# Layer-start, router and closing-scatter rescheduling: one weight residue moved to Pool, router Newton step rewritten, layer-0 transposes reordered, last scatter split

A Trainium2 kernel in raw Bass, reviewed for correctness before it was run.

## The reference

~~~python
import math
import jax, jax.numpy as jnp
from jax import lax
import numpy as np
D_MODEL = 1024
BATCH = 1
SEQ = 256
DEPTH = 2
CHUNK = 128
A_GROUPS = 4
A_GROUP_DIM = 128
A_WIDTH = A_GROUPS * A_GROUP_DIM
B_HEADS = 4
B_HEAD_DIM = 128
B_WIDTH = B_HEADS * B_HEAD_DIM
B_ROT = B_HEAD_DIM // 4
IDX_HEADS = 4
IDX_DIM = 64
IDX_ROT = IDX_DIM // 4
TOPK_MAX = 256
Q_BLOCK = 128
C_WIDTH = 512
CONV_WIDTH = 3
N_BRANCH = 3
D_IN = 2 * A_WIDTH + 3 * B_WIDTH + IDX_HEADS * IDX_DIM + IDX_DIM + IDX_HEADS + 3 * C_WIDTH + N_BRANCH * D_MODEL
N_GROUPS = 4
EXP_PER_GROUP = 8
N_EXPERTS = N_GROUPS * EXP_PER_GROUP
TOP_K_EXP = 2
D_FF_EXPERT = 512
MOE_BLOCK = 128
ROPE_THETA = 500000.0
EPS = 1e-6
NEG = -1e30
kernel_name = "hybrid_gmlp_dsa_shortconv_hiermoe"
def rms_norm(x, g):
    xf = x.astype(jnp.float32)
    y = xf * lax.rsqrt(jnp.mean(xf * xf, axis=-1, keepdims=True) + EPS)
    return (y * g.astype(jnp.float32)).astype(x.dtype)
def layer_norm_noaffine(x):
    xf = x.astype(jnp.float32)
    mu = jnp.mean(xf, axis=-1, keepdims=True)
    var = jnp.mean(jnp.square(xf - mu), axis=-1, keepdims=True)
    return ((xf - mu) * lax.rsqrt(var + EPS)).astype(x.dtype)
def partial_rope(x, positions, rot_dim):
    half = rot_dim // 2
    inv_freq = jnp.float32(ROPE_THETA) ** (-jnp.arange(half, dtype=jnp.float32) * 2.0 / rot_dim)
    ang = positions.astype(jnp.float32)[..., None] * inv_freq
    cos = jnp.cos(ang)[:, :, None, :].astype(x.dtype)
    sin = jnp.sin(ang)[:, :, None, :].astype(x.dtype)
    x1 = x[..., :half]
    x2 = x[..., half:rot_dim]
    rest = x[..., rot_dim:]
    return jnp.concatenate([x1 * cos - x2 * sin, x1 * sin + x2 * cos, rest], axis=-1)
def gmlp_spatial(u, v, ws, bs):
    bsz, s, _ = u.shape
    n = s // CHUNK
    u = jax.nn.gelu(u)
    v = layer_norm_noaffine(jax.nn.gelu(v))
    vc = v.reshape(bsz, n, CHUNK, A_GROUPS, A_GROUP_DIM)
    causal = jnp.tril(jnp.ones((CHUNK, CHUNK), dtype=bool))
    wsm = jnp.where(causal[None], ws, jnp.zeros_like(ws))
    vm = jnp.einsum('gts,bnsgc->bntgc', wsm, vc) + bs.T[None, None, :, :, None]
    return u * vm.reshape(bsz, s, A_WIDTH)
def dsa_attention(q, k, v, qi, ki, wi, positions):
    bsz, s, _ = q.shape
    nblk = s // Q_BLOCK
    n_sel = min(TOPK_MAX, s // 4)
    q = partial_rope(q.reshape(bsz, s, B_HEADS, B_HEAD_DIM), positions, B_ROT)
    k = partial_rope(k.reshape(bsz, s, B_HEADS, B_HEAD_DIM), positions, B_ROT)
    v = v.reshape(bsz, s, B_HEADS, B_HEAD_DIM)
    qi = partial_rope(qi.reshape(bsz, s, IDX_HEADS, IDX_DIM), positions, IDX_ROT)
    ki = partial_rope(ki.reshape(bsz, s, 1, IDX_DIM), positions, IDX_ROT)[:, :, 0]
    wi = wi * (IDX_HEADS ** -0.5)
    key_pos = jnp.arange(s, dtype=jnp.int32)
    def to_blocks(a):
        return a.reshape(bsz, nblk, Q_BLOCK, *a.shape[2:]).swapaxes(0, 1)
    def block(args):
        qb, qib, wib, blk = args
        t = blk * Q_BLOCK + jnp.arange(Q_BLOCK, dtype=jnp.int32)
        rel = jax.nn.relu(jnp.einsum('bthd,bsd->bths', qib, ki).astype(jnp.float32) * (IDX_DIM ** -0.5))
        score = jnp.einsum('bths,bth->bts', rel, wib.astype(jnp.float32))
        causal = key_pos[None, :] <= t[:, None]
        score = jnp.where(causal[None], score, NEG)
        _, sel = lax.top_k(score, n_sel)
        valid = sel <= t[None, :, None]
        kg = jax.vmap(lambda a, i: a[i])(k, sel)
        vg = jax.vmap(lambda a, i: a[i])(v, sel)
        logit = jnp.einsum('bthd,btkhd->bhtk', qb, kg).astype(jnp.float32) * (B_HEAD_DIM ** -0.5)
        logit = jnp.where(valid[:, None], logit, NEG)
        p = jax.nn.softmax(logit, axis=-1).astype(vg.dtype)
        return jnp.einsum('bhtk,btkhd->bthd', p, vg)
    out = lax.map(block, (to_blocks(q), to_blocks(qi), to_blocks(wi), jnp.arange(nblk, dtype=jnp.int32)))
    return out.swapaxes(0, 1).reshape(bsz, s, B_WIDTH)
def short_gated_conv(cb, cc, cx, conv_w):
    z = cc * cx
    s = z.shape[1]
    zp = jnp.pad(z, ((0, 0), (CONV_WIDTH - 1, 0), (0, 0)))
    y = conv_w[0] * zp[:, 0:s]
    for i in range(1, CONV_WIDTH):
        y = y + conv_w[i] * zp[:, i:i + s]
    return cb * y
def token_mixers(h, positions, w_in, ws, bs, conv_w, w_proj_a, w_proj_b, w_proj_c, w_out):
    bsz, s, _ = h.shape
    proj = h @ w_in
    sizes = [A_WIDTH, A_WIDTH, B_WIDTH, B_WIDTH, B_WIDTH, IDX_HEADS * IDX_DIM, IDX_DIM, IDX_HEADS,
             C_WIDTH, C_WIDTH, C_WIDTH, N_BRANCH * D_MODEL]
    cuts = [int(c) for c in np.cumsum(sizes)[:-1]]
    u, va, q, k, vb, qi, ki, wi, cb, cc, cx, gates = jnp.split(proj, cuts, axis=-1)
    ya = gmlp_spatial(u, va, ws, bs)
    yb = dsa_attention(q, k, vb, qi, ki, wi, positions)
    yc = short_gated_conv(cb, cc, cx, conv_w)
    g = jax.nn.sigmoid(gates.astype(jnp.float32)).astype(h.dtype).reshape(bsz, s, N_BRANCH, D_MODEL)
    merged = g[:, :, 0] * (ya @ w_proj_a) + g[:, :, 1] * (yb @ w_proj_b) + g[:, :, 2] * (yc @ w_proj_c)
    return merged @ w_out
def hier_moe(h, rg_w, rg_b, re_w, re_b, w_gate, w_up, w_down):
    bsz, s, d = h.shape
    t_tok = bsz * s
    xt = h.reshape(t_tok, d)
    glog = (xt @ rg_w + rg_b).astype(jnp.float32)
    gprob = jax.nn.softmax(glog, axis=-1)
    grp = jnp.argmax(glog, axis=-1).astype(jnp.int32)
    gw = jnp.take_along_axis(gprob, grp[:, None], axis=1)[:, 0]
    elog = (xt @ re_w + re_b).astype(jnp.float32).reshape(t_tok, N_GROUPS, EXP_PER_GROUP)
    el = jnp.take_along_axis(elog, grp[:, None, None], axis=1)[:, 0]
    tv, ti = lax.top_k(el, TOP_K_EXP)
    tw = jax.nn.softmax(tv, axis=-1) * gw[:, None]
    n_assign = t_tok * TOP_K_EXP
    eid = (grp[:, None] * EXP_PER_GROUP + ti).reshape(n_assign)
    wts = tw.reshape(n_assign)
    tok = jnp.repeat(jnp.arange(t_tok, dtype=jnp.int32), TOP_K_EXP)
    order = jnp.argsort(eid)
    eid_s, wts_s, tok_s = eid[order], wts[order], tok[order]
    counts = jnp.bincount(eid, length=N_EXPERTS)
    start = jnp.cumsum(counts) - counts
    padded = ((counts + MOE_BLOCK - 1) // MOE_BLOCK) * MOE_BLOCK
    pend = jnp.cumsum(padded)
    pstart = pend - padded
    dest = pstart[eid_s] + (jnp.arange(n_assign, dtype=jnp.int32) - start[eid_s])
    n_blocks = -(-n_assign // MOE_BLOCK) + N_EXPERTS
    n_rows = n_blocks * MOE_BLOCK
    buf_tok = jnp.zeros((n_rows,), jnp.int32).at[dest].set(tok_s)
    buf_w = jnp.zeros((n_rows,), jnp.float32).at[dest].set(wts_s)
    block_exp = jnp.minimum(jnp.searchsorted(pend, jnp.arange(n_blocks, dtype=jnp.int32) * MOE_BLOCK, side='right'),
                            N_EXPERTS - 1).astype(jnp.int32)
    def expert_block(args):
        tok_b, e = args
        xb = xt[tok_b]
        hid = jax.nn.silu(xb @ w_gate[e]) * (xb @ w_up[e])
        return hid @ w_down[e]
    yb = lax.map(expert_block, (buf_tok.reshape(n_blocks, MOE_BLOCK), block_exp))
    yb = yb.reshape(n_rows, d) * buf_w[:, None].astype(xt.dtype)
    out = jnp.zeros((t_tok, d), xt.dtype).at[buf_tok].add(yb)
    return out.reshape(bsz, s, d)
def setup_inputs(seed: int = 0) -> dict:
    key = jax.random.key(seed)
    ks = jax.random.split(key, 20)
    f32 = jnp.float32
    nrm = lambda k, shape, scale: jax.random.normal(k, shape, f32) * scale
    return {
        "x": nrm(ks[0], (BATCH, SEQ, D_MODEL), 1.0),
        "positions": jnp.broadcast_to(jnp.arange(SEQ, dtype=jnp.int32), (BATCH, SEQ)),
        "norm_mix_g": 1.0 + nrm(ks[1], (DEPTH, D_MODEL), 0.02),
        "norm_ffn_g": 1.0 + nrm(ks[2], (DEPTH, D_MODEL), 0.02),
        "norm_final_g": 1.0 + nrm(ks[3], (D_MODEL,), 0.02),
        "w_in": nrm(ks[4], (DEPTH, D_MODEL, D_IN), D_MODEL ** -0.5),
        "gmlp_ws": nrm(ks[5], (DEPTH, A_GROUPS, CHUNK, CHUNK), CHUNK ** -0.5),
        "gmlp_b": 1.0 + nrm(ks[6], (DEPTH, A_GROUPS, CHUNK), 0.02),
        "conv_w": nrm(ks[7], (DEPTH, CONV_WIDTH, C_WIDTH), CONV_WIDTH ** -0.5),
        "w_proj_a": nrm(ks[8], (DEPTH, A_WIDTH, D_MODEL), A_WIDTH ** -0.5),
        "w_proj_b": nrm(ks[9], (DEPTH, B_WIDTH, D_MODEL), B_WIDTH ** -0.5),
        "w_proj_c": nrm(ks[10], (DEPTH, C_WIDTH, D_MODEL), C_WIDTH ** -0.5),
        "w_out": nrm(ks[11], (DEPTH, D_MODEL, D_MODEL), D_MODEL ** -0.5),
        "router_group_w": nrm(ks[12], (DEPTH, D_MODEL, N_GROUPS), D_MODEL ** -0.5),
        "router_group_b": nrm(ks[13], (DEPTH, N_GROUPS), 0.01),
        "router_expert_w": nrm(ks[14], (DEPTH, D_MODEL, N_EXPERTS), D_MODEL ** -0.5),
        "router_expert_b": nrm(ks[15], (DEPTH, N_EXPERTS), 0.01),
        "expert_w_gate": nrm(ks[16], (DEPTH, N_EXPERTS, D_MODEL, D_FF_EXPERT), D_MODEL ** -0.5),
        "expert_w_up": nrm(ks[17], (DEPTH, N_EXPERTS, D_MODEL, D_FF_EXPERT), D_MODEL ** -0.5),
        "expert_w_down": nrm(ks[18], (DEPTH, N_EXPERTS, D_FF_EXPERT, D_MODEL), D_FF_EXPERT ** -0.5),
    }
def reference(x, positions, norm_mix_g, norm_ffn_g, norm_final_g, w_in, gmlp_ws, gmlp_b, conv_w,
              w_proj_a, w_proj_b, w_proj_c, w_out, router_group_w, router_group_b,
              router_expert_w, router_expert_b, expert_w_gate, expert_w_up, expert_w_down):
    for l in range(DEPTH):
        h = rms_norm(x, norm_mix_g[l])
        x = x + token_mixers(h, positions, w_in[l], gmlp_ws[l], gmlp_b[l], conv_w[l],
                             w_proj_a[l], w_proj_b[l], w_proj_c[l], w_out[l])
        h = rms_norm(x, norm_ffn_g[l])
        x = x + hier_moe(h, router_group_w[l], router_group_b[l], router_expert_w[l], router_expert_b[l],
                         expert_w_gate[l], expert_w_up[l], expert_w_down[l])
    return rms_norm(x, norm_final_g)
_drawn_inputs = setup_inputs
def setup_inputs(seed=0):
    import zlib
    import numpy as np
    out = dict(_drawn_inputs(seed))
    spreads = {}
    factors = {'norm_final_g': 3.0, 'gmlp_b': 3.575, 'router_group_b': 6.879, 'router_expert_b': 5.078}
    for name, (base, spread) in spreads.items():
        noise = np.random.default_rng([zlib.crc32(name.encode()), seed]).standard_normal(out[name].shape)
        drawn = base * np.exp(spread * noise) if base else spread * noise
        out[name] = __import__('jax').numpy.asarray(drawn.astype(out[name].dtype))
    for name, factor in factors.items():
        out[name] = (out[name] * factor).astype(out[name].dtype)
    return out
~~~

## The kernel before

This version passed the check below.

Parts that the change does not touch are left out, as marked.

~~~python
from contextlib import ExitStack
import numpy as np
import concourse.bass as bass
from concourse import mybir
P = 128
ALU = mybir.AluOpType
ACT = mybir.ActivationFunctionType
AX = mybir.AxisListType
F32 = mybir.dt.float32
F32R = mybir.dt.float32r
BF16 = mybir.dt.bfloat16
I32 = mybir.dt.int32
U32 = mybir.dt.uint32
ROPE_THETA = 500000.0
EPS = 1e-6
NEG = -1e30
TAKEN = -3e38
TWO_PI = 2.0 * np.pi
TWO_PI_HI = 6.28125
TWO_PI_MID = float(np.float32((TWO_PI - TWO_PI_HI) * 2**20 // 1 / 2**20))
TWO_PI_LO = TWO_PI - TWO_PI_HI - TWO_PI_MID
ROUND_MAGIC = 1.5 * 2.0**23
def build_trunk(nc, x_in, positions, norm_mix_g, norm_ffn_g, norm_final_g, w_in, gmlp_ws, gmlp_b, conv_w,
                w_proj_a, w_proj_b, w_proj_c, w_out, router_group_w, router_group_b,
                router_expert_w, router_expert_b, expert_w_gate, expert_w_up, expert_w_down, out):
    _, S, D = x_in.shape
    DEPTH, _, D_IN = w_in.shape
    NT = S // P
    KC = D // P
    HEADS, HD = 4, P
    WB = HEADS * HD
    IH, IDIM = 4, 64
    ROT = HD // 4 // 2
    IROT = IDIM // 4 // 2
    TOPK = min(256, S // 4)
    CONV = conv_w.shape[1]
    NG = router_group_w.shape[2]
    NE = router_expert_w.shape[2]
    EPG = NE // NG
    FF = expert_w_gate.shape[3]
    FC = FF // P
    BLK = 64
    QB = P // BLK
    PARTS = 3
    NORM_COLS = P + 2 * PARTS * QB
    TURNED = NORM_COLS + 2 * PARTS
    MAIN_PAIRS = NE // QB
    OVER_BLOCKS = (2 * S) // BLK
    TAB_BLOCKS = OVER_BLOCKS + QB
    MAX_PAIRS = MAIN_PAIRS + OVER_BLOCKS // QB
    assert (S, D, NT, KC, FC) == (256, 1024, 2, 8, 4) and TOPK % 8 == 0 and TOPK <= P
    LOGIT_SCALE = float(HD) ** -0.5
    IDX_SCALE = float(IDIM) ** -0.5
    IDX_W_SCALE = float(IH) ** -0.5
    N_ROUTE = NG + NE
    C_U, C_VA = 0, WB
    C_Q, C_K, C_V = 2 * WB, 3 * WB, 4 * WB
    C_QI = 5 * WB
    N_IDX = IH * IDIM + IDIM + IH
    C_CB = C_QI + N_IDX
    C_CC, C_CX = C_CB + WB, C_CB + 2 * WB
    C_GATE = C_CB + 3 * WB
    assert C_GATE + 3 * D == D_IN
    SLOTS = 20
    RING_SLOTS = 18
    HT_SLOT, LOW_SLOT = 18, 19
    FINAL_AT = 12
    FINAL_PIECES = ((0, 0, D), (1, 0, 512), (1, 512, D))
    SLOT = 2048
    GROUPS = [C_QI, C_Q, C_K, C_V, C_VA, C_U, C_CX, C_CC, C_CB]
    G_QI, G_Q, G_K, G_V, G_VA, G_U, G_CX, G_CC, G_CB = range(9)
    BRANCHES = (1, 2, 0)
# ... lines 73 to 78 left out
    STEPS = list(range(9))
# ... lines 80 to 82 left out
    RESULT = {step: n for n, step in enumerate(STEPS)}
    N_RESULTS = len(STEPS)
# ... lines 85 to 88 left out
    USES = []
# ... lines 90 to 92 left out
    USE = {use: i for i, use in enumerate(USES)}
    MIX_SLOTS = len(USES)
    HALF_USES = [i for i, (step, part) in enumerate(USES) if part == 0 and (token_major(step) or step in (out_of(0), out_of(1)))]
    PAIR_SLOTS = 6 * QB
    STAGES = 6
    RAW0, RAWS = 12, 6
    HIGH_AT = (2, 9, 10, 11)
    HIGHS = len(HIGH_AT)
    GATES_AT, MERGED_AT, EARLY_AT = 6, 8, 3
    FEWER_FROM = 30
# ... lines 103 to 112 left out
    RAW_USES = [sum(1 for i in range(MIX_SLOTS) if raw_slot(i) == s) for s in range(SLOTS)]
    MAIN_SLOTS = MAIN_PAIRS * PAIR_SLOTS
    SINGLES_TO, SINGLES_FROM = SLOTS + 2 * PAIR_SLOTS, MAIN_SLOTS - 2 * PAIR_SLOTS
# ... lines 116 to 125 left out
    GUEST = 4
    IN_RING = [n for n in range(MAIN_SLOTS) if n != GUEST and signals(n)]
    LOADS = [sum(1 for n in IN_RING if n % SLOTS == s) for s in range(SLOTS)]
    ARRIVAL = [(signalled(n) % SLOTS, sum(1 for m in IN_RING if m <= signalled(n) and m % SLOTS == signalled(n) % SLOTS))
# ... lines 130 to 132 left out
    LAST = MAIN_PAIRS - 1
    OVER_SLOTS = [pair_slot(LAST, p) for p in range(PAIR_SLOTS)]
# ... lines 135 to 137 left out
    DVE_MIX = 139
    MEMBER = -1024.0
    TRIG_READY = 11
    with ExitStack() as ctx:
        place = {}
        def sb(name, shape, dt=F32):
            place[name] = -(-nc.sbuf_base // 32) * 32, shape
            return ctx.enter_context(nc.sbuf_tensor(name, shape, dt))
# ... lines 146 to 148 left out
        def psum(name):
            return ctx.enter_context(nc.psum_tensor(name, [P, 2, 512], F32))
        def sem(name):
            return ctx.enter_context(nc.semaphore(name))
# ... lines 153 to 252 left out
        FFN_COLS = DEPTH * (KC + CONV * 4)
# ... lines 254 to 290 left out
        NBL = NE + TAB_BLOCKS
# ... lines 292 to 326 left out
        FIRST = {0: (sb("first_rows", [P, SLOT // 2]), 0),
# ... lines 328 to 411 left out
        diag_dve = sem("diag_dve")
        row_dve = sem("row_dve")
        layer_params = sem("layer_params")
        inv_dve = sem("inv_dve")
        causal_set = sem("causal_set")
        left_x = sem("left_x")
        rstd_dve = sem("rstd_dve")
        hT_dve = sem("hT_dve")
        low_dve = sem("low_dve")
        branch_low_dve = sem("branch_low_dve")
        merged_low_dve = sem("merged_low_dve")
        dve_out = sem("dve_out")
        idx_roped = sem("idx_roped")
        q_roped = sem("q_roped")
        k_roped = sem("k_roped")
        score_dve = sem("score_dve")
        exp_args = sem("exp_args")
        probs = sem("probs")
        v_normed = sem("v_normed")
# ... lines 431 to 468 left out
        def unit_slots(unit):
            return [2 * unit, 2 * unit + 1]
        def high_and_low(i):
            return [slot_parts[s][:, 0:words_of(i)] for s in (high_slot(i), raw_slot(i))]
        def mix_slot(i):
            return slot(raw_slot(i), words_of(i))
        def sync_program(sp):
            for t in range(NT):
                sp.dma_start(x[:, t, :], x_in[0, t * P:(t + 1) * P, :]).then_inc(x_landed[t], 16)
            for l in range(DEPTH):
                over = over_next if l else 0
# ... lines 480 to 539 left out
                UP_PIECES = ((0, SLOT // 2, tail_up_landed), (SLOT // 2, SLOT, None))
                DOWN_PIECES = ((0, SLOT // 2, tail_landed), (SLOT // 2, SLOT, None))
# ... lines 542 to 647 left out
                with sp.If(over_next > over):
                    with sp.Fori(0, nc.s_assert_within(over_next - over, 0, OVER_BLOCKS // QB)) as i:
                        experts = [sp.value_load(over_i[0:1, bass.ds(i * QB + j, 1)], min_val=0, max_val=NE - 1)
                                   for j in range(QB)]
                        for k in range(STAGES):
# ... lines 653 to 658 left out
                            for j in range(QB):
                                load_part(part_of(k, j), [l * NE + e for e in experts], OVER_SLOTS[part_of(k, j)])
            sp.wait_ge(pair_freed, (end - 1) * STAGES + 1)
            sp.dma_start(gfin, norm_final_g.rearrange("(a d) -> a d", a=1).to_broadcast([P, D])).then_inc(gfin_landed, 16)
            for i, (t, lo, hi) in enumerate(FINAL_PIECES):
# ... lines 664 to 666 left out
        def router_loads(sp, l, done):
            with nc.allow_non_contiguous_dma(reason="a few gains"):
                if l:
                    sp.wait_ge(x_added, done * 2 + 1)
                sp.dma_start(r_w[:, :, 0:NG], router_group_w.rearrange("l (c p) n -> l p c n", p=P)[l]).then_inc(router_landed, 16)
                sp.dma_start(r_w[:, :, NG:], router_expert_w.rearrange("l (c p) n -> l p c n", p=P)[l]).then_inc(router_landed, 16)
# ... lines 673 to 679 left out
        def pool_program(pool):
            gp = nc.gpsimd
            gp.memset(ones[:, :], 1.0).then_inc(ones_set, 1)
            gp.memset(ident[:, :], 0.0).then_inc(zeroed, 1)
            gp.memset(before[:, :], 0.0).then_inc(zeroed, 1)
            gp.memset(causal[:, :], 0.0).then_inc(zeroed, 1)
            gp.memset(cumA[:, :], 0.0)
            gp.memset(cumB[:, :], 0.0)
# ... lines 688 to 693 left out
            gp.iota(thresholds[:, :], pattern=[[BLK, S // BLK - 1]], base=BLK, channel_multiplier=0, allow_small_or_imprecise_dtypes=True)
            pool.wait_ge(zeroed, 3)
            gp.affine_select(out=ident[:, :], in_=ident[:, :], compare_op=ALU.not_equal, fill=1.0, base=0,
                             pattern=[[-1, P]], channel_multiplier=1).then_inc(consts, 1)
            gp.affine_select(out=before[:, :], in_=before[:, :], compare_op=ALU.is_ge, fill=1.0, base=0,
                             pattern=[[-1, P]], channel_multiplier=1).then_inc(consts, 1)
            gp.affine_select(out=causal[:, :], in_=causal[:, :], compare_op=ALU.is_ge, fill=NEG, base=P,
                             pattern=[[-1, S]], channel_multiplier=1).then_inc(consts, 1)
            for l in range(DEPTH):
                pool.wait_ge(wsT_act, l + 1)
                alone(pool)
                gp.affine_select(out=wsT[:, :, :], in_=wsT[:, :, :], compare_op=ALU.is_ge, fill=0.0, base=0,
                                 pattern=[[0, HEADS], [1, P]], channel_multiplier=-1).then_inc(tri_done, 1)
                def x_rest(t):
                    pool.wait_ge(mid_x, l * 4 + 2 + t + 1)
                    gp.tensor_tensor(x_part(x_low, 1, t), remains(t), x_part(x_mid, 1, t), ALU.subtract).then_inc(low_pool, 1)
                def x_behind_high(t):
                    pool.wait_ge(high_x, l * 4 + 2 + t + 1)
                    gp.tensor_tensor(remains(t), x_piece(1, t), x_part(x_high, 1, t), ALU.subtract).then_inc(left_x, 1)
                pool.wait_ge(low_lower, l * 2 + 1)
                x_behind_high(0)
                x_rest(0)
                pool.wait_ge(low_lower, l * 2 + 2)
                x_behind_high(1)
                x_rest(1)
        def scalar_program(act):
# ... lines 720 to 728 left out
            for l in range(DEPTH):
                over = over_next if l else 0
                start = over + l * MAIN_PAIRS
                def even_bank(ps, b, dst, gain):
                    for c in range(2):
                        ins = sc.activation(dst[:, 2 * b + c, :], ps[:, b % 2, c * S:(c + 1) * S], ACT.Copy,
                                            scale=gain[:, 2 * b + c:2 * b + c + 1])
                    ins.then_inc(hT_act, 1)
                def mixing_norm():
# ... lines 738 to 740 left out
                    for i in range(2):
                        for b in (2 * i, 2 * i + 1):
                            if l and b == 0 or not l and b == 2:
                                high(unit_slots(0)[0])
                            if l and b == 2:
                                high(unit_slots(0)[1])
                            act.wait_ge(hT_ps, l * 4 + b + 1)
                            even_bank((psC, psD)[i], b, hT_high, cols[:, l * KC:(l + 1) * KC])
                    if l == 0:
# ... lines 750 to 754 left out
                    sqrt_table()
                    act.wait_ge(x_landed[0], 16)
                    act.wait_ge(x_added, start * 2 + 1)
                    sc.activation(xn[:, 0:D], x[:, 0, :], ACT.Square, accum_out=ss[:, 0:1]).then_inc(ss_act, 1)
                    root_of(0)
                def router_norm():
# ... lines 761 to 944 left out
            act.wait_ge(x_added, end * 2)
            sc.activation(xn[:, D:D + 512], x[:, 1, 0:512], ACT.Square, accum_out=ss[:, 1:2]).then_inc(ss_act, 1)
            act.wait_ge(last_added, DEPTH * 2)
            sc.activation(xn[:, 512:D], x[:, 0, 512:D], ACT.Square, accum_out=ss_upper[:, 0:1]).then_inc(ss_act, 1)
            act.wait_ge(inv_dve, 4 * DEPTH + 1)
            sc.activation(rstd[:, :], inv[:, :], ACT.Sqrt).then_inc(root, 1)
        def vector_program(dve):
# ... lines 952 to 958 left out
            v.memset(pairs_i[:, :], 0).then_inc(pairs_known, 1)
            v.memset(total[:, :], 0.0).then_inc(x_added, 1)
            dve.wait_ge(consts, 3)
            v.tensor_copy(ones_r[:, :], ones[:, :])
            dve.wait_ge(pos_landed, 16)
            v.tensor_copy(pos_rows, pos_i).then_inc(pos_rows_dve, 1)
            dve.wait_ge(gains_ps, 1)
            v.tensor_copy(cols[:, 0:DEPTH * KC], psB[:, 0, 0:DEPTH * KC]).then_inc(setup_done, 1)
            dve.wait_ge(pos_ps, 1)
            setup(v.tensor_copy(pos_f[:, :], psB[:, 1, 0:NT]))
# ... lines 969 to 987 left out
            def rest_of_cols():
                dve.wait_ge(cols_ps, 1)
                v.tensor_copy(cols[:, DEPTH * KC:], psB[:, 0, DEPTH * KC:cols.shape[1]]).then_inc(cols_read, 1)
            def variance(src, scale, step):
                step(v.tensor_scalar(var[:, :], src, scale, EPS, ALU.mult, ALU.add))
                v.reciprocal(inv[:, :], var[:, :]).then_inc(inv_dve, 1)
            def newton_step(n, step, result=rstd):
                dve.wait_ge(root, n)
# ... lines 996 to 999 left out
            for l in range(DEPTH):
                linked = [0]
                def link(ins, wait_alone=False):
                    linked[0] += 1
                    ins.then_inc(dve_link, 1)
                    dve.wait_ge(dve_link, l * DVE_MIX + linked[0])
                    if wait_alone:
                        alone(dve)
                def low(*uses):
                    for i in uses:
                        dve.wait_ge(high_act, l * MIX_SLOTS + i + 1)
                        high_part, low_part = high_and_low(i)
                        v.tensor_tensor(low_part, mix_slot(i), high_part, ALU.subtract).then_inc(low_dve, 1)
                def parameters():
                    dve.wait_ge(router_landed, 16 * (3 + 2 * (l + 1)))
                    v.tensor_copy(g_ffn[:, :], g_ffn_all[:, bass.ds(l, 1), :].rearrange("p l c -> p (l c)"))
                    gain = cols[:, FFN_COLS + l * KC:FFN_COLS + (l + 1) * KC].unsqueeze(2)
                    v.tensor_tensor(r_w[:, :, :], r_w[:, :, :], gain.to_broadcast([P, KC, N_ROUTE]), ALU.mult)
                    v.tensor_copy(r_b[:, 0:NG], rgb_all[:, bass.ds(l, 1), :].rearrange("p l n -> p (l n)"))
                    v.tensor_copy(r_b[:, NG:], reb_all[:, bass.ds(l, 1), :].rearrange("p l n -> p (l n)")).then_inc(layer_params, 1)
                def squares():
                    link(v.tensor_tensor_reduce(xn[:, D:2 * D], x[:, 1, :], x[:, 1, :], 1.0, 0.0, ALU.mult, ALU.add, ss[:, 1:2]))
                    dve.wait_ge(ss_act, l * 2 + 1)
                    variance(ss[:, :], 1.0 / D, link)
                def mixing_norm():
                    for b in range(4):
                        if l and b % 2 == 0:
                            low(unit_slots(0)[b // 2])
                        if l == 0 and b == 2:
                            low(unit_slots(0)[0])
                        dve.wait_ge(hT_act, l * 4 + b + 1)
                        for c in range(2):
                            m = 2 * b + c
                            ins = v.scalar_tensor_tensor(hT_low[:, m, :], (psC, psD)[b // 2][:, b % 2, c * S:(c + 1) * S],
                                                         cols[:, l * KC + m:l * KC + m + 1], hT_high[:, m, :],
                                                         ALU.mult, ALU.subtract)
                        ins.then_inc(hT_dve, 1)
# ... lines 1037 to 1040 left out
                    squares()
                    newton_step(l * 4 + 1, link, rstd_mix).then_inc(rstd_dve, 1)
                    dve.wait_ge(rstd_dve, l * 3 + 1)
                    for t in range(NT):
                        ins = v.tensor_scalar(rstd_diag[:, t, :], ident[:, :], rstd_mix[:, t:t + 1], None, ALU.mult)
                    ins.then_inc(diag_dve, 1)
                def x_rest(t):
                    dve.wait_ge(mid_x, l * 4 + t + 1)
                    v.tensor_tensor(x_part(x_low, 0, t), remains(t), x_part(x_mid, 0, t), ALU.subtract).then_inc(low_lower, 1)
                def x_behind_high(t):
                    dve.wait_ge(high_x, l * 4 + t + 1)
                    v.tensor_tensor(remains(t), x_piece(0, t), x_part(x_high, 0, t), ALU.subtract).then_inc(left_x, 1)
                def router_square(t):
                    unread = uT[:, :, :].rearrange("p h s -> p (h s)")[:, 512 * t:512 * t + 512]
                    link(v.tensor_tensor_reduce(unread, x[:, t, 512:D], x[:, t, 512:D], 1.0, 0.0, ALU.mult, ALU.add, ss_upper[:, t:t + 1]))
                    link(v.scalar_tensor_tensor(var[:, t:t + 1], ss_upper[:, t:t + 1], 1.0 / D, ss[:, t:t + 1], ALU.mult, ALU.add))
                    v.reciprocal(inv[:, t:t + 1], var[:, t:t + 1]).then_inc(inv_dve, 1)
                def router_rstd(t):
                    r, step = rstd[:, t:t + 1], newton[:, t:t + 1]
                    dve.wait_ge(root, l * 4 + t + 3)
                    link(v.scalar_tensor_tensor(step, r, -0.5, r, ALU.mult, ALU.mult))
                    link(v.tensor_tensor(step, step, var[:, t:t + 1], ALU.mult))
                    v.scalar_tensor_tensor(r, step, 1.5, r, ALU.add, ALU.mult).then_inc(rstd_dve, 1)
                    dve.wait_ge(rstd_dve, l * 3 + t + 2)
                def chosen(t):
                    scores = psB[:, t, 0:N_ROUTE]
                    dve.wait_ge(route_ps, l * 2 + t + 1)
                    v.scalar_tensor_tensor(glog[:, t, 0:NG], scores[:, 0:NG], rstd[:, t:t + 1], r_b[:, 0:NG], ALU.mult, ALU.add).then_inc(dve_link, 1)
                    linked[0] += 1
                    v.scalar_tensor_tensor(elog[:, t].rearrange("p g e -> p (g e)"), scores[:, NG:], rstd[:, t:t + 1],
                                           r_b[:, NG:], ALU.mult, ALU.add)
                    dve.wait_ge(dve_link, l * DVE_MIX + linked[0])
# ... lines 1073 to 1088 left out
                def result(n):
                    dve.wait_ge(mixed, l * N_RESULTS + n + 1)
                    return (psA, psB)[n % 2]
                dve.wait_ge(x_landed[1], 16)
                mixing_norm()
                def rope(view, cos_t, sin_t, heads, half):
# ... lines 1095 to 1125 left out
                if l:
                    v.memset(causal[:, 0:P], 0.0)
                    v.tensor_scalar(causal[:, P:], before_b[:, :], NEG, None, ALU.mult).then_inc(causal_set, 1)
                    dve.wait_ge(causal_set, l)
                dve.wait_ge(layer_params, l + 1)
# ... lines 1131 to 1207 left out
                v.tensor_tensor(yb_low.rearrange("p (b h) s -> p b (h s)", b=2), psD[:, :, :],
                                ybT[:, :, :].rearrange("p (b h) s -> p b (h s)", b=2), ALU.subtract).then_inc(branch_low_dve, 1)
                dve.wait_ge(branch_act, l * 2 + 1)
                v.tensor_tensor(branch_low[2][:, :, :], ycT[:, :, :], branch_high[2][:, :, :], ALU.subtract).then_inc(branch_low_dve, 1)
                low(*unit_slots(11))
                over = over_next if l else 0
# ... lines 1214 to 1227 left out
                dve.wait_ge(branch_act, l * 2 + 2)
                v.tensor_tensor(branch_low[0][:, :, :], uT[:, :, :], ya_high, ALU.subtract).then_inc(branch_low_dve, 1)
                low(*unit_slots(13))
                def merged_part(half):
                    dve.wait_ge(merged_act, l * 2 + half + 1)
                    v.tensor_tensor(merged_low[half].rearrange("p (b c) s -> p b (c s)", b=2), (psC, psD)[half][:, :, :],
                                    merged_high[:, 4 * half:4 * half + 4, :].rearrange("p (b c) s -> p b (c s)", b=2),
                                    ALU.subtract).then_inc(merged_low_dve, 1)
                for half in range(2):
                    dst = merged[:, :, 512 * half:512 * half + 512]
# ... lines 1238 to 1266 left out
                def mixed_in(half, t):
                    n = RESULT[out_of(half)]
                    to = x[:, t, 512 * half:512 * half + 512]
                    if t == 0:
                        dve.wait_ge(out_ps, l * 2 + half + 1)
                        v.tensor_tensor(to, to, (psA, psB)[n % 2][:, 0, :], ALU.add).then_inc(x_mixed, 1)
                    else:
                        v.tensor_tensor(to, to, result(n)[:, 1, :], ALU.add).then_inc(dve_out, 1)
                mixed_in(0, 0)
                x_behind_high(0)
                mixed_in(0, 1)
                x_rest(0)
                x_behind_high(1)
                dve.wait_ge(ss_act, l * 2 + 2)
                v.tensor_scalar(ss[:, :], ss[:, :], 1.0 / D, EPS, ALU.mult, ALU.add)
                mixed_in(1, 0)
                dve.wait_ge(x_mixed, l * 2 + 2)
                router_square(0)
                router_rstd(0)
                x_rest(1)
                chosen(0)
                mixed_in(1, 1)
                choice_known(0)
                dve.wait_ge(dve_out, (l + 1) * len(on_dve))
                router_square(1)
                first_choice(0, first_sel)
                router_rstd(1)
                chosen(1)
                choice_known(1)
# ... lines 1296 to 1298 left out
                v.tensor_tensor(ex[:, :, 0:NG], glog[:, :, 0:NG], gtop[:, :, 0:1].to_broadcast([P, NT, NG]), ALU.subtract)
                v.tensor_tensor(ex[:, :, NG:NG + 1], etop[:, :, 1:2], etop[:, :, 0:1], ALU.subtract).then_inc(route_args, 1)
                def gathered_half(g, b):
                    dve.wait_ge(gather_ps, g * 2 + b + 1)
# ... lines 1303 to 1338 left out
                def y_rest(g, n, to):
                    dve.wait_ge(y_act, g * 2 + n + 1)
                    v.tensor_tensor(to[:, 1, :], psC[:, n, :], to[:, 0, :], ALU.subtract).then_inc(y_dve, 1)
                def add_half(g, n, ps):
                    dve.wait_ge(scatter_ps[n], g + 1)
                    to = x[:, :, n * 512:(n + 1) * 512]
                    v.tensor_tensor(to, to, ps[:, :, :], ALU.add).then_inc(x_added, 1)
                def add_rows(g, last=False):
                    if not last:
                        add_half(g, 0, psA)
# ... lines 1349 to 1352 left out
                    for n, ps in ((0, psA), (1, psB)):
                        to = x[:, :, n * 512:(n + 1) * 512]
                        dve.wait_ge(last_scatter, l * 2 + n + 1)
                        v.tensor_tensor(to[:, 0, :], to[:, 0, :], ps[:, 0, :], ALU.add).then_inc(last_added, 1)
                        dve.wait_ge(scatter_ps[n], g + 1)
                        v.tensor_tensor(to[:, 1, :], to[:, 1, :], ps[:, 1, :], ALU.add).then_inc(x_added, 1)
                def choose_next(i, g):
                    dve.wait_ge(selT_ps, g + 1)
                    choose(i + 1, g + 1)
                    choose_weights(i + 1)
                def pair_rest(g, gather_next, beside_down=None):
                    dve.wait_ge(pair_freed, g * STAGES + 4)
                    dve.wait_ge(silu_act, g + 1)
                    v.scalar_tensor_tensor(hid, silu, slot_scale, psB[:, 1, :], ALU.mult, ALU.mult).then_inc(hid_done, 1)
                    if gather_next:
                        gathered_half(g + 1, 0)
# ... lines 1369 to 1436 left out
                add_rows(end - 1, last=True)
                dve.wait_ge(x_added, end * 2 + 1)
                assert linked[0] == DVE_MIX, f"DVE_MIX = {linked[0]}"
            link_n = [0]
            def last(ins):
                link_n[0] += 1
                ins.then_inc(final_link, 1)
# ... lines 1444 to 1448 left out
            last(v.scalar_tensor_tensor(var[:, :], ss_upper[:, :], 1.0 / D, ss[:, :], ALU.mult, ALU.add))
            v.reciprocal(inv[:, :], var[:, :]).then_inc(inv_dve, 1)
            dve.wait_ge(root, 4 * DEPTH + 1)
            last(v.scalar_tensor_tensor(newton[:, :], rstd[:, :], -0.5, rstd[:, :], ALU.mult, ALU.mult))
# ... lines 1453 to 1458 left out
        def tensor_program(pe):
# ... lines 1460 to 1464 left out
            def gains_turned():
                pe.wait_ge(consts, 3)
                pe.wait_ge(gains_landed, 16)
                te.transpose(psB[:, 0, 0:DEPTH * KC], rows[0:DEPTH * KC, :], ident[0:DEPTH * KC, 0:DEPTH * KC]).then_inc(gains_ps, 1)
                pe.wait_ge(pos_rows_dve, 1)
                te.transpose(psB[:, 1, 0:NT], pos_rows, ident[0:NT, 0:NT]).then_inc(pos_ps, 1)
            def rows_turned():
                pe.wait_ge(gains_landed, 16)
                pe.wait_ge(rows_landed, 32)
                pe.wait_ge(setup_done, 1)
                te.transpose(psB[:, 0, 0:n_rows], rows[:, :], ident[0:n_rows, 0:n_rows]).then_inc(cols_ps, 1)
            for l in range(DEPTH):
                over = over_next if l else 0
                done = over + l * MAIN_PAIRS
                def split(i):
                    pe.wait_ge(low_dve, l * MIX_SLOTS + i + 1)
                    return [w.rearrange("p (c n) -> p c n", c=4) for w in high_and_low(i)]
                TERMS = ((0, 0), (0, 1), (1, 0))
                def product(o, xs, ws, weights_stationary, start, stop):
                    for i, (a, b) in enumerate(TERMS):
                        first, second = (ws[b], xs[a]) if weights_stationary else (xs[a], ws[b])
                        ins = te.matmul(o, first, second, start=start and i == 0, stop=stop and i == len(TERMS) - 1)
                    return ins
                def free_result(n):
                    if n < 2:
# ... lines 1490 to 1492 left out
                    else:
                        pe.wait_ge(dve_out, l * len(on_dve) + 1 + on_dve.index(n - 2))
                def spin(n):
                    for _ in range(n):
                        te.matmul(psD[:, 1, 0:P], ones_plain, ident[:, :], start=True, stop=True)
# ... lines 1498 to 1501 left out
                def route(half, t):
# ... lines 1503 to 1505 left out
                    return ins
                def turned_pair(b, t):
                    for c in range(2):
                        m = 2 * b + c
                        ins = te.transpose((psC, psD)[b // 2][:, b % 2, c * S + t * P:c * S + t * P + P], x[:, t, m * P:(m + 1) * P], ident[:, :])
                    return ins
                def norm_transposes():
                    if l:
                        pe.wait_ge(last_added, l * 2 - 1)
                        for b in range(2):
                            turned_pair(b, 0)
                        pe.wait_ge(x_added, done * 2)
                        for b in range(2):
                            turned_pair(b, 1).then_inc(hT_ps, 1)
                        pe.wait_ge(last_added, l * 2)
                        for b in range(2, 4):
                            turned_pair(b, 0)
                        pe.wait_ge(x_added, done * 2 + 1)
                        for b in range(2, 4):
                            turned_pair(b, 1).then_inc(hT_ps, 1)
                        return
                    gains_turned()
                    for t in range(NT):
                        pe.wait_ge(x_landed[t], 16)
                        for b in range(4):
                            ins = turned_pair(b, t)
                            if t == NT - 1:
                                ins.then_inc(hT_ps, 1)
                    rows_turned()
                def group(step):
                    n = N_IDX if step == G_QI else WB
                    ps = (psA, psB)[RESULT[step] % 2]
                    free_result(RESULT[step])
                    if l == 0 and step == G_Q:
                        pe.wait_ge(cols_read, 1)
                    if step == G_QI:
                        for i in range(2):
                            use = USE[step, i]
                            w = [part.rearrange("p (c n) -> p c n", c=4) for part in high_and_low(use)]
                            for a, b in TERMS:
                                for c in range(4):
                                    k = 4 * i + c
                                    if (a, b) == (0, 0) and c == 0:
                                        pe.wait_ge(high_act, l * MIX_SLOTS + use + 1)
                                    if (a, b) == (0, 0) and c % 2 == 0:
                                        pe.wait_ge(hT_act, l * 4 + k // 2 + 1)
                                    if (a, b) == (0, 1) and c == 0:
                                        pe.wait_ge(low_dve, l * MIX_SLOTS + use + 1)
                                    if (a, b) == (1, 0) and c % 2 == 0:
                                        pe.wait_ge(hT_dve, l * 4 + k // 2 + 1)
                                    for t in range(NT):
                                        ins = te.matmul(ps[:, t, 0:n], (hT_high, hT_low)[a][:, k, t * P:(t + 1) * P], w[b][:, c, :],
                                                        start=(a, b) == (0, 0) and k == 0, stop=(a, b) == (1, 0) and k == KC - 1)
                            ins.then_inc((half_used, mixed)[i], 1)
                        return
                    if token_major(step):
                        for i in range(2):
# ... lines 1563 to 1588 left out
                def index_scores():
                    pe.wait_ge(idxT_act, l + 1)
                    pe.wait_ge(row_dve, l * 2 + 1)
                    for b, ps, nk in ((0, psD, P), (1, psC, S)):
# ... lines 1593 to 1597 left out
                        ins.then_inc(score_ps, 1)
                def head_transposes(src, ps, ready, freed, done_sem):
                    pe.wait_ge(ready, l + 1)
                    freed()
# ... lines 1602 to 1755 left out
                GATHER_TERMS = [(x_high, 0), (x_mid, 0), (x_low, 0), (x_high, 1), (x_mid, 1), (x_low, 1)]
# ... lines 1757 to 1818 left out
                    if not tail and i * PAIR_SLOTS + part_of(4 + k, 0) == SLOTS:
                        pe.wait_ge(early_landed[0], (l + 1) * 16)
                        pe.wait_ge(early_landed[2], (l + 1) * 16)
                    if not tail and i * PAIR_SLOTS + part_of(4 + k, 0) == SLOTS + 1:
                        pe.wait_ge(second_landed, (l + 1) * 16 * QB)
                    for n in range(2):
                        for c in range(2):
                            ins = products(n, c)
                    ins.then_inc(pair_freed, 1)
                def scatter(g, n, last=False):
                    ps = psB if last and n else psA
                    y = y_final if last and n else y_main
                    if n == 0:
                        pe.wait_ge(selT_act, g + 1)
                    elif not last:
                        pe.wait_ge(x_added, g * 2 + 2)
                    pe.wait_ge(y_dve, g * 2 + n + 1)
                    for t in range(NT):
                        te.matmul(ps[:, t, :], selT[:, t, :], y[:, 0, :], start=True, stop=False)
                        ins = te.matmul(ps[:, t, :], selT[:, t, :], y[:, 1, :], start=False, stop=True)
                        if last and t == 0:
                            ins.then_inc(last_scatter, 1)
                    ins.then_inc(scatter_ps[n], 1)
                def pair(g, i, first, gather_next, tail=False):
                    pe.wait_ge(xT_done, g * 2 + 1)
                    gate_up(i, 0, tail)
                    pe.wait_ge(xT_done, g * 2 + 2)
                    if not first:
                        scatter(g - 1, 0)
                    gate_up(i, 1, tail)
                    if gather_next and not first:
                        scatter(g - 1, 1)
# ... lines 1851 to 1857 left out
                    if gather_next:
                        pe.wait_ge(sel_ready, g + l + 2)
                        pe.wait_ge(x_added, g * 2 + 1)
                        gather(0)
                    else:
# ... lines 1863 to 1878 left out
                for b in range(2):
                    gather_term(b, 0)
                pe.wait_ge(mid_x, l * 4 + 3)
                for b in range(2):
                    gather_term(b, 1)
                pe.wait_ge(low_lower, l * 2 + 1)
                pe.wait_ge(low_pool, l * 2 + 1)
                for b in range(2):
                    gather_term(b, 2)
                spin(3)
                pe.wait_ge(members, l * 2 + 2)
                ranked(psC[:, 0, 0:NE], order_b, 1, stop=True).then_inc(rank_ps, 1)
                for t in range(NT):
                    ranked(psC[:, 1, 0:NE], ones_b, t, start=t == 0, stop=t == 1)
                spin(1)
                pe.wait_ge(high_x, (l + 1) * 4)
                pe.wait_ge(mid_x, (l + 1) * 4)
                pe.wait_ge(low_lower, (l + 1) * 2)
                pe.wait_ge(low_pool, (l + 1) * 2)
# ... lines 1898 to 1907 left out
                end = over_next + (l + 1) * MAIN_PAIRS
                with pe.Fori(0, nc.s_assert_within(over_next - over + 1, 1, MAX_PAIRS - LAST)) as i:
                    g = done + LAST + i
                    pe.wait_ge(sel_ready, g + l + 1)
                    pe.wait_ge(x_added, g * 2 - 1)
                    gather(0)
                    gather(1)
                    pair(g, i, False, False, tail=True)
                for n in range(2):
                    scatter(end - 1, n, last=True)
        @block.sync
        def _(sp):
            sync_program(sp)
        @block.gpsimd
        def _(pool):
            pool_program(pool)
        @block.scalar
        def _(act):
            scalar_program(act)
# ... lines 1927 to 1932 left out
_INS = ['x', 'positions', 'norm_mix_g', 'norm_ffn_g', 'norm_final_g', 'w_in', 'gmlp_ws', 'gmlp_b', 'conv_w',
        'w_proj_a', 'w_proj_b', 'w_proj_c', 'w_out', 'router_group_w', 'router_group_b',
        'router_expert_w', 'router_expert_b', 'expert_w_gate', 'expert_w_up', 'expert_w_down']
def kernel(**inputs):
# ... lines 1937 to 1940 left out
    for name in _INS:
        a = np.ascontiguousarray(inputs[name])
        arrays[f"in_{name}_dram"] = a
        args.append(nc.dram_tensor(f"in_{name}_dram", a.shape, mybir.dt.from_np(a.dtype), kind="ExternalInput").ap())
    shape = tuple(inputs['x'].shape)
    args.append(nc.dram_tensor("out_0_dram", shape, F32, kind="ExternalOutput").ap())
# ... lines 1947 to 1950 left out
~~~

## The change

The change shortens several critical stretches between phases. In the second layer, Pool computes the low half of the first weight slot so that the Vector engine can reach the normalised activations sooner. Layer 0 finishes its transposes bank by bank and keeps the PE busy with dummy products. The router's rstd refinement uses per-partition scalars, and the closing scatter of each layer starts on the high half of `y` while the low half is still being formed.

~~~diff
--- before.py
+++ after.py
@@ -417,8 +417,9 @@
         left_x = sem("left_x")
         rstd_dve = sem("rstd_dve")
         hT_dve = sem("hT_dve")
         low_dve = sem("low_dve")
+        first_low_pool = sem("first_low_pool")
         branch_low_dve = sem("branch_low_dve")
         merged_low_dve = sem("merged_low_dve")
         dve_out = sem("dve_out")
         idx_roped = sem("idx_roped")
@@ -699,8 +700,12 @@
                              pattern=[[-1, P]], channel_multiplier=1).then_inc(consts, 1)
             gp.affine_select(out=causal[:, :], in_=causal[:, :], compare_op=ALU.is_ge, fill=NEG, base=P,
                              pattern=[[-1, S]], channel_multiplier=1).then_inc(consts, 1)
             for l in range(DEPTH):
+                if l:
+                    pool.wait_ge(high_act, l * MIX_SLOTS + 1)
+                    high_part, low_part = high_and_low(0)
+                    gp.tensor_tensor(low_part, mix_slot(0), high_part, ALU.subtract).then_inc(first_low_pool, 1)
                 pool.wait_ge(wsT_act, l + 1)
                 alone(pool)
                 gp.affine_select(out=wsT[:, :, :], in_=wsT[:, :, :], compare_op=ALU.is_ge, fill=0.0, base=0,
                                  pattern=[[0, HEADS], [1, P]], channel_multiplier=-1).then_inc(tri_done, 1)
@@ -1022,10 +1027,10 @@
                     dve.wait_ge(ss_act, l * 2 + 1)
                     variance(ss[:, :], 1.0 / D, link)
                 def mixing_norm():
                     for b in range(4):
-                        if l and b % 2 == 0:
-                            low(unit_slots(0)[b // 2])
+                        if l and b == 2:
+                            low(unit_slots(0)[1])
                         if l == 0 and b == 2:
                             low(unit_slots(0)[0])
                         dve.wait_ge(hT_act, l * 4 + b + 1)
                         for c in range(2):
@@ -1052,16 +1057,16 @@
                     v.tensor_tensor(remains(t), x_piece(0, t), x_part(x_high, 0, t), ALU.subtract).then_inc(left_x, 1)
                 def router_square(t):
                     unread = uT[:, :, :].rearrange("p h s -> p (h s)")[:, 512 * t:512 * t + 512]
                     link(v.tensor_tensor_reduce(unread, x[:, t, 512:D], x[:, t, 512:D], 1.0, 0.0, ALU.mult, ALU.add, ss_upper[:, t:t + 1]))
-                    link(v.scalar_tensor_tensor(var[:, t:t + 1], ss_upper[:, t:t + 1], 1.0 / D, ss[:, t:t + 1], ALU.mult, ALU.add))
+                    link(v.tensor_scalar(var[:, t:t + 1], ss_upper[:, t:t + 1], 1.0 / D, ss[:, t:t + 1], ALU.mult, ALU.add))
                     v.reciprocal(inv[:, t:t + 1], var[:, t:t + 1]).then_inc(inv_dve, 1)
                 def router_rstd(t):
                     r, step = rstd[:, t:t + 1], newton[:, t:t + 1]
                     dve.wait_ge(root, l * 4 + t + 3)
-                    link(v.scalar_tensor_tensor(step, r, -0.5, r, ALU.mult, ALU.mult))
-                    link(v.tensor_tensor(step, step, var[:, t:t + 1], ALU.mult))
-                    v.scalar_tensor_tensor(r, step, 1.5, r, ALU.add, ALU.mult).then_inc(rstd_dve, 1)
+                    link(v.tensor_scalar(step, r, r, -0.5, ALU.mult, ALU.mult))
+                    link(v.tensor_scalar(step, step, var[:, t:t + 1], 1.5, ALU.mult, ALU.add))
+                    v.tensor_scalar(r, step, r, None, ALU.mult).then_inc(rstd_dve, 1)
                     dve.wait_ge(rstd_dve, l * 3 + t + 2)
                 def chosen(t):
                     scores = psB[:, t, 0:N_ROUTE]
                     dve.wait_ge(route_ps, l * 2 + t + 1)
@@ -1281,10 +1286,10 @@
                 v.tensor_scalar(ss[:, :], ss[:, :], 1.0 / D, EPS, ALU.mult, ALU.add)
                 mixed_in(1, 0)
                 dve.wait_ge(x_mixed, l * 2 + 2)
                 router_square(0)
+                x_rest(1)
                 router_rstd(0)
-                x_rest(1)
                 chosen(0)
                 mixed_in(1, 1)
                 choice_known(0)
                 dve.wait_ge(dve_out, (l + 1) * len(on_dve))
@@ -1476,9 +1481,9 @@
             for l in range(DEPTH):
                 over = over_next if l else 0
                 done = over + l * MAIN_PAIRS
                 def split(i):
-                    pe.wait_ge(low_dve, l * MIX_SLOTS + i + 1)
+                    pe.wait_ge(low_dve, l * (MIX_SLOTS - 1) + i + 1)
                     return [w.rearrange("p (c n) -> p c n", c=4) for w in high_and_low(i)]
                 TERMS = ((0, 0), (0, 1), (1, 0))
                 def product(o, xs, ws, weights_stationary, start, stop):
                     for i, (a, b) in enumerate(TERMS):
@@ -1524,15 +1529,20 @@
                         for b in range(2, 4):
                             turned_pair(b, 1).then_inc(hT_ps, 1)
                         return
                     gains_turned()
-                    for t in range(NT):
-                        pe.wait_ge(x_landed[t], 16)
-                        for b in range(4):
-                            ins = turned_pair(b, t)
-                            if t == NT - 1:
-                                ins.then_inc(hT_ps, 1)
+                    pe.wait_ge(x_landed[0], 16)
+                    for b in range(2):
+                        turned_pair(b, 0)
+                    pe.wait_ge(x_landed[1], 16)
+                    for b in range(2):
+                        turned_pair(b, 1).then_inc(hT_ps, 1)
+                    for b in range(2, 4):
+                        turned_pair(b, 0)
+                        turned_pair(b, 1).then_inc(hT_ps, 1)
                     rows_turned()
+                    for _ in range(5):
+                        te.matmul(psA[:, 1, 0:P], ones_plain, ident[:, :], start=True, stop=True)
                 def group(step):
                     n = N_IDX if step == G_QI else WB
                     ps = (psA, psB)[RESULT[step] % 2]
                     free_result(RESULT[step])
@@ -1549,9 +1559,12 @@
                                         pe.wait_ge(high_act, l * MIX_SLOTS + use + 1)
                                     if (a, b) == (0, 0) and c % 2 == 0:
                                         pe.wait_ge(hT_act, l * 4 + k // 2 + 1)
                                     if (a, b) == (0, 1) and c == 0:
-                                        pe.wait_ge(low_dve, l * MIX_SLOTS + use + 1)
+                                        if l and use == 0:
+                                            pe.wait_ge(first_low_pool, l)
+                                        else:
+                                            pe.wait_ge(low_dve, l * (MIX_SLOTS - 1) + use + 1)
                                     if (a, b) == (1, 0) and c % 2 == 0:
                                         pe.wait_ge(hT_dve, l * 4 + k // 2 + 1)
                                     for t in range(NT):
                                         ins = te.matmul(ps[:, t, 0:n], (hT_high, hT_low)[a][:, k, t * P:(t + 1) * P], w[b][:, c, :],
@@ -1824,22 +1837,30 @@
                     for n in range(2):
                         for c in range(2):
                             ins = products(n, c)
                     ins.then_inc(pair_freed, 1)
-                def scatter(g, n, last=False):
-                    ps = psB if last and n else psA
-                    y = y_final if last and n else y_main
+                def scatter(g, n):
                     if n == 0:
                         pe.wait_ge(selT_act, g + 1)
-                    elif not last:
+                    else:
                         pe.wait_ge(x_added, g * 2 + 2)
                     pe.wait_ge(y_dve, g * 2 + n + 1)
                     for t in range(NT):
+                        te.matmul(psA[:, t, :], selT[:, t, :], y_main[:, 0, :], start=True, stop=False)
+                        ins = te.matmul(psA[:, t, :], selT[:, t, :], y_main[:, 1, :], start=False, stop=True)
+                    ins.then_inc(scatter_ps[n], 1)
+                def scatter_high_first(g, n):
+                    ps, y = ((psA, y_main), (psB, y_final))[n]
+                    if n == 0:
+                        pe.wait_ge(selT_act, g + 1)
+                        pe.wait_ge(x_added, g * 2 + 1)
+                    pe.wait_ge(y_act, g * 2 + n + 1)
+                    for t in range(NT):
                         te.matmul(ps[:, t, :], selT[:, t, :], y[:, 0, :], start=True, stop=False)
-                        ins = te.matmul(ps[:, t, :], selT[:, t, :], y[:, 1, :], start=False, stop=True)
-                        if last and t == 0:
-                            ins.then_inc(last_scatter, 1)
-                    ins.then_inc(scatter_ps[n], 1)
+                    pe.wait_ge(y_dve, g * 2 + n + 1)
+                    for t in range(NT):
+                        te.matmul(ps[:, t, :], selT[:, t, :], y[:, 1, :], start=False, stop=True).then_inc(
+                            (last_scatter, scatter_ps[n])[t], 1)
                 def pair(g, i, first, gather_next, tail=False):
                     pe.wait_ge(xT_done, g * 2 + 1)
                     gate_up(i, 0, tail)
                     pe.wait_ge(xT_done, g * 2 + 2)
@@ -1884,9 +1905,9 @@
                 pe.wait_ge(low_lower, l * 2 + 1)
                 pe.wait_ge(low_pool, l * 2 + 1)
                 for b in range(2):
                     gather_term(b, 2)
-                spin(3)
+                spin(2)
                 pe.wait_ge(members, l * 2 + 2)
                 ranked(psC[:, 0, 0:NE], order_b, 1, stop=True).then_inc(rank_ps, 1)
                 for t in range(NT):
                     ranked(psC[:, 1, 0:NE], ones_b, t, start=t == 0, stop=t == 1)
@@ -1913,9 +1934,9 @@
                     gather(0)
                     gather(1)
                     pair(g, i, False, False, tail=True)
                 for n in range(2):
-                    scatter(end - 1, n, last=True)
+                    scatter_high_first(end - 1, n)
         @block.sync
         def _(sp):
             sync_program(sp)
         @block.gpsimd
~~~

## The check

The check is the build for the chip, then a run in the instruction-level simulator with its race detector on. The run must end, and the outputs must be finite and agree with the reference within bounds. The ways it can end:

A. it passes
B. a data race: two accesses to the same memory (SBUF, PSUM or DRAM) that nothing orders, a PSUM bank conflict among them
C. a semaphore race: a wait that different increments can meet, or an increment or clear that is not ordered with a wait and can change what the wait sees
D. deadlock or hang: instructions wait on each other for ever, whether the build finds the cycle, the simulator stops, or the run times out
E. NaN or inf turns up in an output or on the way
F. wrong values: finite, but they differ from the reference by more than the check allows
G. a read of memory that was never written or still holds another tile's data, or an access out of bounds
H. the build refuses the kernel: no space, an operand or instruction that the hardware rules do not allow, or a check of the builder such as low-precision accumulation
I. the chip stops the program with an error

## The review, before the run

**Weight residue on Pool, counts.** At l=1 the Vector engine no longer runs `low(0)`, so `low_dve` rises by MIX_SLOTS in layer 0 and by MIX_SLOTS-1 in layer 1. Use i≥1 of layer 1 brings it to MIX_SLOTS+i. The new wait, `l * (MIX_SLOTS - 1) + i + 1`, is MIX_SLOTS+i at l=1 and i+1 at l=0, so both match. Use 0 at l=1 waits on `first_low_pool` ≥ 1, which has exactly one increment. A hidden `low_dve` wait still using the old stride would hang at the end of layer 1. The shown consumers, `split` and the G_QI branch, are both updated.

**Weight residue on Pool, ordering.**
- Pool waits for `high_act` ≥ MIX_SLOTS+1. That is ACT's first `high` of layer 1, which itself must follow the slot's load.
- The low part overwrites the raw slot. PE reads it only after `first_low_pool`, and `half_used` follows those products. A later reload or high-slot rewrite that waits on PE therefore also follows Pool.
- Pool blocks here before `wsT_act`. `high(unit_slots(0)[0])` sits at b=0 of ACT's `mixing_norm`, the start of the layer, and needs nothing from Pool's `tri_done` of that layer. No cycle appears.
- The Vector engine still waits `hT_act`, which ACT raises after `high(0)`, so dropping its `high_act` wait loses no ordering.

**Closing scatter.**
- The high products now start at `y_act`. The Vector engine reads the same `to[:, 0, :]` in `y_rest` under the same count, so that half is complete.
- The old `y_dve` wait implied that the Vector engine had drained psA. The new code replaces this with `x_added` ≥ 2g+1. `total`'s memset contributes 1 and each pair contributes 2, so `add_half(g-1, 1)` brings it to exactly 2g+1. Its scatter was issued inside `pair(end-1)`, so the wait can be met.
- psB for n=1 held gate and up, and its bank 0 later held transposes of `hid`, which ACT copies out before it raises `y_act`. Gate and up are consumed before `hid_done`, which the down products need and which precedes `y_act`.
- The two t groups lie in different 2 KiB banks. Interleaving their starts therefore clears no other group's written bits (the Trainium skill, "PSUM — Partial Sum Buffer").
- `(last_scatter, scatter_ps[n])[t]` gives one increment of each per n, as before. Both `y_dve` waits remain before the next layer reuses psC.

**Layer-0 transposes.** `hT_ps` still rises in the order b=0,1,2,3, and each increment follows both t transposes of that bank. ACT reads bank b while PE writes another bank. x is waited for in both halves.

**Dummy products.** The five matmuls write psA bank 1. Setup shown uses psB, and transposes use psC and psD. G_QI later opens psA with start=True. `ident` is covered by `consts` ≥ 3. The Vector engine reads `ones` under that same wait, so `ones_plain` is covered if it is a view of `ones`.

**Router arithmetic.** The steps are step = r·r·(-0.5), step = step·var + 1.5 and r = step·r, the same Newton formula. var = ss_upper/D + ss is unchanged. A pointer scalar read right after its producer would be stale without a wait (the Trainium skill, "VectorE: DVE Perf Modes"). `step` and `var` are linked, `r` comes after `root`, and `ss` was written before the `x_mixed` wait. Link counts are unchanged at two per function, so `DVE_MIX` = 139 holds. Differences are only in rounding.

**`x_rest(1)` moved.** It passes only `router_rstd(0)`. Its `mid_x` wait needs `x_behind_high(1)`, already issued. ACT's root needs `router_square(0)`, also already issued. `left_x` keeps its order, because Pool's part still waits for `high_x` and `low_lower`.

**`spin(2)`.** This changes timing only.

**Least trusted.** The `low_dve` recount deserves the least trust, because parts of ACT and sync are not shown. Pool's write of the low-part dtype comes second.

Chances: A 86%, B 4%, C 1%, D 4%, E 0.5%, F 2%, G 1%, H 1%, I 0.5%.

Forecast: A

## The result

The version passed the check. It also gave the right result on a Trainium2 chip.

## Which parts matter

Each of these was run through the same check:

- the change without its part at lines 1480 to 1535 (from `pe.wait_ge(low_dve, l * MIX_SLOTS + i + 1)`) of the kernel before: deadlocked ("DeadlockException: Deadlock detected! / simulate(): machine quiescent with 63 timeline(s) still parked — deadlock: /   core 0 I-12545: parked on DeviceAcquire { device: Engine { engine: Activation, component: WAIT_STAGE }, role: OTHER, parts: DeviceParts { mask: 65535, mode: 0 } }")

## Why

**The recount of `low_dve`.** This is the place the run with a part left out decides. `low` on the Vector engine adds one to `low_dve` per use. Layer 0 still runs every use, so it leaves the count at MIX_SLOTS. In layer 1, use 0 has gone to Pool, which counts on `first_low_pool`. Use i ≥ 1 then brings `low_dve` to MIX_SLOTS + i, and the layer ends at 2·MIX_SLOTS − 1.

The new wait in `split`, `pe.wait_ge(low_dve, l * (MIX_SLOTS - 1) + i + 1)`, asks for i + 1 in layer 0 and MIX_SLOTS + i in layer 1. Both are the counts just after use i.

The old line, `pe.wait_ge(low_dve, l * MIX_SLOTS + i + 1)`, asks for one more in layer 1. In code order the Vector engine's `low` of use i, the holder, comes before its `low` of use i + 1. PE's `split(i)`, the waiter, would wait for the later of the two. For the last use it would wait for 2·MIX_SLOTS, and no instruction makes that increment.

The run that kept the old text at lines 1480 to 1535 deadlocked, as this count predicts. It also put back the old transpose order and dropped the dummy products. The old order belonged to a version that passed, and the dummy products carry no semaphore, so the `split` line is the cause by reasoning. The message prints one of 63 parked timelines, on Activation. Which wait closed the standstill, and at which use, is not shown.

**Use 0 of layer 1.** Pool waits on `high_act` for `l * MIX_SLOTS + 1`, then subtracts and raises `first_low_pool`. PE's (0, 1) term waits `pe.wait_ge(first_low_pool, l)`, which is 1. Without that branch PE would wait for `low_dve` at MIX_SLOTS, already reached in layer 0, and could read the slot before Pool wrote it (not run).

**The closing scatter.** `y_act` lets the high products start before the low half of `y` exists. `pe.wait_ge(x_added, g * 2 + 1)` protects psA: the memset of `total` gives 1 and each of the g earlier pairs gives 2, so the Vector engine has finished its last read of psA. The low products still wait for `y_dve`. The two t groups lie in different banks of `ps`, so starting both before finishing either keeps both sums. Each n still raises `last_scatter` and `scatter_ps[n]` once, through `(last_scatter, scatter_ps[n])[t]`. Without the `x_added` wait, nothing in the code shown keeps PE from writing psA while `add_half` reads it (not run).

**The router step.** The three new lines compute −0.5·r·r, then that times `var` plus 1.5, then that times r, which is the old formula. `step` and `var` are read as pointer scalars or inputs only after a `link` wait. The number of links stays at two in each function, so `assert linked[0] == DVE_MIX` holds.

**Layer-0 transposes.** Both `x_landed` waits precede every transpose of their half, and `hT_ps` still rises in the order b = 0 to 3.

The evidence does not isolate the scatter, the router rewrite, the moved `x_rest(1)` or `spin(2)`. The whole version passed with them, and their safety margins were not run. Nothing shown measures the speed gained.

## On a chip

This version also gave the right result on a Trainium2 chip, which does not settle timing that varies from run to run, or other inputs. The router step reads `var` and `r` as `[P, 1]` scalars and `step` as a `[P, 1]` input soon after they are written, and the Trainium skill, "VectorE: DVE Perf Modes", says a `[P, 1]` scalar read by the very next Vector instruction with no semaphore between is stale on the chip; here the `link`, `rstd_dve` and `root` waits order them in the code.

## The review in hindsight

The forecast of A was right, and the deciding step was the count: "`low_dve` rises by MIX_SLOTS in layer 0 and by MIX_SLOTS-1 in layer 1", checked against the new wait for both layers. The review then said that a wait "still using the old stride would hang at the end of layer 1". The run with lines 1480 to 1535 left out has exactly such a wait in `split`, and it deadlocked.

One detail was stated more firmly than the shown code allows. The hang need not come at the end of layer 1. With the old stride, every `split(i)` there before the last use's waits for the residue of use i + 1, so PE could stand still earlier if the Vector engine needs PE's result before it reaches that use. The tool message does not say where it stopped.

The scatter argument, with `x_added` at 2g + 1 and separate banks for the two t groups, agrees with the pass.

## What to carry to other kernels

When one instance of a repeated job moves to another engine, the old counting semaphore rises less in each trip that lost the instance, so recompute every wait on it from the counts really reached: the total of the earlier trips and the place within the trip. Here the first trip kept every instance, so a wait left on the old stride passes there, where the stride is multiplied by zero, and asks for one increment too many in the next. Give the moved job its own semaphore, and check that every reader of its result waits on that.
